# A change to a kernel

A Trainium2 kernel in Tile. Each change is traced through the code before it is run; then its result is given, and at the end why.

## The inputs

From the reference program:

~~~python
D_MODEL = 1024
BATCH = 1
SEQ = 1024
DEPTH = 2
N_MIXERS = 2
HEAD_DIM_A = 64
DIL_GROUPS = ((128, 1), (512, 4), (2048, 16))
HEADS_PER_GROUP_A = 6
N_HEADS_A = HEADS_PER_GROUP_A * len(DIL_GROUPS)
WIDTH_A = N_HEADS_A * HEAD_DIM_A
N_BUCKETS = 32
T5_MAX_DISTANCE = 1024
N_HEADS_B = 16
QK_NOPE_DIM = 64
QK_ROPE_DIM = 32
V_HEAD_DIM = 64
Q_LORA_RANK = 256
KV_LORA_RANK = 128
WIDTH_B = N_HEADS_B * V_HEAD_DIM
IN_B = Q_LORA_RANK + KV_LORA_RANK + QK_ROPE_DIM + WIDTH_B
ROPE_THETA = 10000.0
Q_BLOCK = 128
DEPTH_A = (DEPTH + N_MIXERS - 1) // N_MIXERS
DEPTH_B = DEPTH // N_MIXERS
DEEPNORM_ALPHA = (2.0 * DEPTH) ** 0.25
DEEPNORM_BETA = (8.0 * DEPTH) ** -0.25
LN_EPS = 1e-5
RMS_EPS = 1e-6
NEG_INF = -1e30
DA_HEADS = 4
DA_QK_DIM = 64
DA_V_DIM = 2 * DA_QK_DIM
DA_ROT_DIM = DA_QK_DIM // 4
ROPE_THETA_2 = 500000.0
RET_HEADS = 4
RET_QK_DIM = 32
RET_V_DIM = 2 * RET_QK_DIM
RET_THETA = 10000.0
RET_CHUNK = 128
POOL_GROUPS = 4
POOL_DIM = 64
IN_WIDTH = 2560
D_FF = 2816
def setup_inputs(seed=0):
    out = dict(first_inputs(seed))
    for name, value in second_inputs(seed + 1).items():
        if name != "x":
            out[name + "_2"] = value
    return out
def setup_inputs(seed=0):
    import zlib
    import numpy as np
    out = dict(_drawn_inputs(seed))
    spreads = {}
    factors = {'rel_bias': 8.0, 'ada_b': 8.0, 'b_q_norm': 8.0, 'b_w_uq': 7.866, 'b_kv_norm': 8.0}
    for name, (base, spread) in spreads.items():
        noise = np.random.default_rng([zlib.crc32(name.encode()), seed]).standard_normal(out[name].shape)
        drawn = base * np.exp(spread * noise) if base else spread * noise
        out[name] = __import__('jax').numpy.asarray(drawn.astype(out[name].dtype))
    for name, factor in factors.items():
        out[name] = (out[name] * factor).astype(out[name].dtype)
    return out
~~~

## The kernel

This version passes the check below. Parts that the changes do not touch are left out, as marked.

~~~python
import itertools
import math
from contextlib import ExitStack, contextmanager
import numpy as np
import concourse.bass as bass
import concourse.bacc as bacc
import concourse.tile as tile
from concourse import bass_utils, mybir
from concourse.masks import make_identity
F32 = mybir.dt.float32
F32R = mybir.dt.float32r
I32 = mybir.dt.int32
AF = mybir.ActivationFunctionType
OP = mybir.AluOpType
# ... lines 15 to 17 left out
P = 128
S = 1024
D = 1024
NT = 8
KT = 8
NEG = -1e30
WA = 1152
DILS = (1, 4, 16)
ALPHA = 4.0 ** 0.25
HB = 16
IN_B = 1440
DFF = 2816
NCT = DFF // P
def host_constants():
# ... lines 32 to 34 left out
    for g, dil in enumerate(DILS):
        for i in range(512):
            off = i - 255
            if abs(off) > 64:
                oh[32, g, i] = 1.0
                continue
# ... lines 41 to 86 left out
class UT:
    def __init__(self, k, name):
        self.hi = [k.ut.tile([P, 4, KT, P], F32R, tag=f"uh{h}", name=f"uh{h}_{name}") for h in range(2)]
        self.lo = [k.ut.tile([P, 4, KT, P], F32R, tag=f"ul{h}", name=f"ul{h}_{name}") for h in range(2)]
    def rhs(self, part, half, kt):
        return (self.hi if part == 0 else self.lo)[half][:, :, kt, :]
    def lhs(self, part, t, kt):
        return (self.hi if part == 0 else self.lo)[t // 4][:, t % 4, kt, :]
class Pools:
    def __init__(self, rest, tags):
        self.rest, self.tags = rest, tags
    def tile(self, shape, dtype, **kw):
        return self.tags.get(kw.get("tag"), self.rest).tile(shape, dtype, **kw)
class TagPool:
    def __init__(self, k, ctx, name, bufs, side):
        self.k, self.ctx, self.name, self.bufs, self.side, self.pools = k, ctx, name, bufs, side, {}
    def reserve(self, *tags):
        for t in tags:
            self.pools[t] = self.k.pool(self.ctx, f"{self.name}_{t}", bufs=self.bufs, side=self.side)
    def tile(self, shape, dtype, **kw):
        t = kw.get("tag") or kw["name"]
        if t.startswith("dconst"):
            return self.pools["dconst"].tile(shape, dtype, **kw)
        if t not in self.pools:
            self.reserve(t)
        return self.pools[t].tile(shape, dtype, **kw)
PASSES = ((1, 0), (0, 0), (0, 1))
class Kern:
    def __init__(self, nc, tc, ins, out):
# ... lines 116 to 118 left out
        self.pin = False
        self.ps = Pools(None, {})
    def mm(self, *args, **kw):
        ins = self.nc.tensor.matmul(*args, **kw)
        if self.pin:
            self.tc.keep_in_program_order(ins)
    def tr(self, *args):
        ins = self.nc.tensor.transpose(*args)
        if self.pin:
            self.tc.keep_in_program_order(ins)
    def nm(self, s):
        self.n += 1
        return f"{s}_{self.n}"
    def pool(self, ctx, name, bufs=1, space=None, side="left"):
        kw = {} if space is None else {"space": space}
# ... lines 134 to 136 left out
    def tags(self, ctx, name, bufs=1, side="left"):
# ... lines 138 to 142 left out
    def pp(self, tag, bufs, shape=None):
        return self.ps.tile(shape or [P, 512], F32, tag=tag, bufs=bufs, name=self.nm(tag))
    def raw(self, shape=None):
        return self.wr.tile(shape or [P, 1024], F32, tag="wr", bufs=5, name=self.nm("wr"))
    def split(self, hi, lo, src, scale=None):
        nc = self.nc
        if scale is None:
# ... lines 150 to 154 left out
    def wsplit(self, hi, lo, raw, eng=None, cut=1):
        self.nc.vector.tensor_copy(hi, raw)
        n = hi.shape[-1] // cut
        for c in range(cut):
            cs = slice(c * n, (c + 1) * n)
            (eng or self.nc.gpsimd).tensor_tensor(lo[..., cs], raw[..., cs], hi[..., cs].bitcast(F32), OP.subtract)
    def bcast_load(self, dst, row):
        self.nc.sync.dma_start(dst, row.partition_broadcast(P))
    def load_w(self, pool, w, c0, n, kts=KT, tag="w", bufs=None, dve=0, cut=1):
        nc = self.nc
        step = min(kts, max(1, 1024 // n))
        res = []
        kw = {} if bufs is None else {"bufs": bufs}
        for k0 in range(0, kts, step):
            m = min(step, kts - k0)
            r = self.raw([P, step, n])
            nc.sync.dma_start(r[:, :m], w[k0 * P:(k0 + m) * P, c0:c0 + n].rearrange("(k p) n -> p k n", p=P))
            hi = pool.tile([P, step, n], F32R, tag=tag + "h", name=self.nm(tag + "h"), **kw)
            lo = pool.tile([P, step, n], F32R, tag=tag + "l", name=self.nm(tag + "l"), **kw)
            eng = nc.vector if dve and (k0 // step) % dve == 0 else nc.gpsimd
            self.wsplit(hi[:, :m], lo[:, :m], r[:, :m], eng, cut)
            res += [(hi[:, j], lo[:, j]) for j in range(m)]
        return res
    def gemm_T(self, w, ut, out, cols=slice(0, P)):
# ... lines 179 to 190 stand in the diff
        for kt in range(kts):
            for a, b in PASSES:
                self.mm(ps, lhs(b, kt), w[kt][a][:, cols], start=(m == 0), stop=(m == 3 * kts - 1))
                m += 1
    def transposes(self, dst, src, n):
        for k in range(n):
            self.tr(dst[:, k], src[:, k * P:(k + 1) * P], self.ident)
    def to_T(self, src, ut, t):
        for h in range(2):
            ps = self.pp("t", 2, [P, 4, P])
            self.transposes(ps, src[:, h * 512:(h + 1) * 512], 4)
            ks = slice(h * 4, h * 4 + 4)
            self.split(ut.hi[t // 4][:, t % 4, ks], ut.lo[t // 4][:, t % 4, ks], ps)
    def rsqrt(self, y, v, pool, src=None, mul=1.0, eps=0.0):
        nc = self.nc
        t = pool.tile(list(v.shape), F32, tag="rs", bufs=4, name=self.nm("rs"))
        yi = y.bitcast(I32)
        if src is not None:
            nc.vector.tensor_scalar(v, src, mul, eps, OP.mult, OP.add)
        nc.vector.tensor_scalar(yi, v.bitcast(I32), 1, None, OP.arith_shift_right)
        if v.shape[-1] == 1 and len(v.shape) == 2:
            m = pool.tile(list(v.shape), F32, tag="rs2", bufs=4, name=self.nm("rs"))
            nc.vector.tensor_scalar(m, v, -0.5, None, OP.mult)
            nc.vector.tensor_scalar(yi, yi, -1, 0x5F3759DF, OP.mult, OP.add)
            for _ in range(3):
                nc.vector.scalar_tensor_tensor(t, y, y, m, OP.mult, OP.mult)
                nc.vector.scalar_tensor_tensor(y, t, 1.5, y, OP.add, OP.mult)
            return
        nc.vector.tensor_scalar(yi, yi, -1, 0x5F3759DF, OP.mult, OP.add)
        for _ in range(3):
            nc.vector.tensor_tensor(t, y, y, OP.mult)
            nc.vector.scalar_tensor_tensor(t, t, -0.5, v, OP.mult, OP.mult)
            nc.vector.scalar_tensor_tensor(y, t, 1.5, y, OP.add, OP.mult)
    def silu2(self, out, src, tmp):
        self.nc.scalar.activation(tmp, src, AF.Tanh, scale=0.5)
        self.nc.vector.scalar_tensor_tensor(out, tmp, 1.0, src, OP.add, OP.mult)
# ... lines 227 to 234 left out
    def setup(self, ctx):
# ... lines 236 to 238 left out
        self.ut = self.pool(ctx, "ut")
        self.dr = self.pool(ctx, "dram", space=DRAM)
        self.ident = self.cp.tile([P, P], F32, name="ident")
        make_identity(nc, self.ident)
        self.xs = [self.dr.tile([S, D], F32, name=f"xs{j}") for j in range(2)]
        self.modd = self.dr.tile([4, 1024], F32, name="modd")
    def transposed_columns(self, dst, rows_ap, nrow, pool):
        nc = self.nc
        t = pool.tile([nrow, P], F32, tag="tc", bufs=2, name=self.nm("tc"))
        nc.sync.dma_start(t, rows_ap)
        ps = self.pp("t", 2)
        self.tr(ps[:, :nrow], t, self.ident[:nrow, :nrow])
        nc.vector.tensor_copy(dst, ps[:, :nrow])
    def phase_A(self, x_in):
        nc, i = self.nc, self.i
        with ExitStack() as ctx:
            self.wp = self.tags(ctx, "wp", bufs=3)
            ut = UT(self, "a")
            cs = self.cp.tile([P, KT], F32, name="cs")
            tvd = self.dr.tile([18, 512], F32, name="tvd")
            tbd = self.dr.tile([18, P, 512], F32, name="tbd")
            with ExitStack() as c0:
                tp = self.tags(c0, "a0", side="right")
                self.psum(c0, "txm")
                c8 = tp.tile([P, KT], F32, name="c8")
                self.transposed_columns(c8, i["c"].rearrange("o (k p) -> (o k) p", p=P), KT, tp)
                self.silu2(cs, c8, cs)
                nc.vector.tensor_scalar(cs, cs, 0.5, None, OP.mult)
                xT = tp.tile([P, KT, S], F32, name="xT")
# ... lines 268 to 278 left out
                self.ones = self.cp.tile([P, 1], F32, name="ones")
                nc.vector.memset(self.ones, 1.0)
                mc = tp.tile([P, 16], F32, name="mc")
                self.transposed_columns(mc, i["ada_b"][0, 0:2048].rearrange("(k p) -> k p", p=P), 16, tp)
                nc.vector.tensor_scalar(mc[:, 8:], mc[:, 8:], 1.0, None, OP.add)
                cz = tp.tile([P, KT + 1, 256], F32, name="cz")
                nc.gpsimd.memset(cz, 0.0)
                for kt in range(KT + 1):
                    nc.gpsimd.tensor_copy(cz[:, kt, ::17], (cs[:, kt:kt + 1] if kt < KT else self.ones).to_broadcast([P, 16]))
                acc = tp.tile([P, 2, 1024], F32, name="acc")
                mp = self.pp("m", 1, [16, P])
                self.ready[0] = self.load_w(self.wp, i["a_w_in"][0], 0, P)
                def add_rows(j, kt, src, start=False, stop=False):
                    for q in range(8):
                        c = j * 8 + q
                        self.mm(mp, cz[:, kt, c * 16:c * 16 + 16], src[:, q * P:(q + 1) * P],
                                         start=start and c == 0, stop=stop and c == 15)
                KD = 6
                for kt in range(KT):
                    for j in range(2):
                        r = self.raw()
                        nc.sync.dma_start(r, i["ada_w"][0, kt * P:(kt + 1) * P, j * 1024:(j + 1) * 1024])
                        if kt >= KD:
                            add_rows(j, kt, r, kt == KD)
                        elif kt == 0:
                            nc.vector.tensor_scalar(acc[:, j], r, cs[:, 0:1], None, OP.mult)
                        else:
                            nc.vector.scalar_tensor_tensor(acc[:, j], r, cs[:, kt:kt + 1], acc[:, j], OP.mult, OP.add)
                for j in range(2):
                    add_rows(j, KT, acc[:, j], stop=True)
                row = tp.tile([16, P], F32, name="row")
                nc.vector.tensor_copy(row, mp)
                mt = self.pp("t", 2)
                self.tr(mt[:, :16], row, self.ident[:16, :16])
                nc.vector.tensor_tensor(mc, mc, mt[:, :16], OP.add)
                for kt in range(KT):
                    xm = tp.tile([P, S], F32, tag="xt", bufs=4, name=self.nm("xm"))
                    nc.vector.tensor_scalar(xm, xT[:, kt], mc[:, 8 + kt:9 + kt], mc[:, kt:kt + 1], OP.mult, OP.add)
                    for h in range(2):
                        hs = slice(h * 512, (h + 1) * 512)
# ... lines 319 to 328 left out
                tvs = []
                for g in range(3):
                    ps = self.pp("x", 4)
                    self.mm(ps[:6, :], rb[:, g * 6:(g + 1) * 6], oh[:, g, :], start=True, stop=True)
                    tvs.append(tp.tile([6, 512], F32, tag="tv", bufs=3, name=self.nm("tv")))
                    nc.vector.tensor_copy(tvs[g], ps[:6, :])
                for g in range(3):
                    nc.sync.dma_start(tvd[g * 6:(g + 1) * 6, :], tvs[g])
                    nc.sync.dma_start(tbd[g * 6:(g + 1) * 6],
                                      tvd[g * 6:(g + 1) * 6, None, :].to_broadcast([6, P, 512]))
            self.psum(ctx, "tg")
            c1 = ExitStack()
            self.psum(c1, "", "so")
            ag = self.tags(ctx, "ag")
            lp = Pools(self.tags(c1, "al", side="right"), {t: ag for t in ("sg", "wb", "xs", "o")})
            yT = self.dr.tile([WA, S], F32, name="yTa")
            std = self.dr.tile([3, S, 12], F32, name="std")
            wtd = self.dr.tile([3, 3, 2, S], F32, name="wtd")
            parts = [([3 * g + hp for g in range(3)], yT.rearrange("(g h p) n -> h g p n", g=3, p=P)[hp])
# ... lines 348 to 405 stand in the diff
        nc = self.nc
        c0 = g * 384 + hp * P
        w = self.load_w(self.wp, w_in, 3 * WA + c0, P)
# ... lines 409 to 459 stand in the diff
        c0 = g * 384 + hp * P
        def perm(ap):
            return ap.rearrange("p (i d) -> p d i", d=dil)
        def flat(ap):
            return ap.rearrange("p (d i) -> p d i", d=dil)
        hl = S // dil // 2
        halves = [slice(0, hl), slice(hl, 2 * hl)]
        out = res[hp * 3 + g] = []
        def project(wc, evac):
# ... lines 469 to 477 stand in the diff
                out.append((t, None))
                copy = nc.scalar.copy if nme == "q" else nc.vector.tensor_copy
                yield from project(wc, lambda h, ps: copy(flat(t)[:, :, halves[h]], ps))
            else:
                hi = lp.tile([P, S], F32R, tag=nme + "h", bufs=2, name=self.nm(nme + "h"))
                lo = lp.tile([P, S], F32R, tag=nme + "l", bufs=2, name=self.nm(nme + "l"))
                out.append((hi, lo))
                yield from project(wc, lambda h, ps: self.split(flat(hi)[:, :, halves[h]], flat(lo)[:, :, halves[h]], ps))
        vt = lp.tile([P, S], F32, tag="vt", bufs=1, name=self.nm("vt"))
        yield from project(2 * WA, lambda h, ps: nc.scalar.copy(flat(vt)[:, :, halves[h]], ps))
        vh = lp.tile([P, NT, P], F32R, tag="vh", bufs=2, name=self.nm("vh"))
        vl = lp.tile([P, NT, P], F32R, tag="vl", bufs=2, name=self.nm("vl"))
        out.append((vh, vl))
        for h in range(2):
            tp = self.pp("t", 2, [P, 4, P])
            self.transposes(tp, vt[:, h * 512:(h + 1) * 512], 4)
            self.split(vh[:, h * 4:h * 4 + 4], vl[:, h * 4:h * 4 + 4], tp)
        yield
    def dil_batches(self, lp, hp, g, tbd, std, qkv, os):
# ... lines 497 to 499 left out
        def perm(ap):
            return ap.rearrange("p (i d) -> p d i", d=dil)
        def flat(ap):
            return ap.rearrange("p (d i) -> p d i", d=dil)
        o = os[hp, g] = lp.tile([P, S], F32, tag="o", bufs=3, name=self.nm("o"))
        class Head:
            def __init__(self, a):
                self.a, self.r0 = a, a * 64
                T = lp.tile([P, 384], F32, tag="T", bufs=2, name=kern.nm("T"))
                src = tbd[g * 6 + hp * 2 + a]
# ... lines 510 to 514 left out
                if g == 0:
                    bat.append((64, 128, [(0, 0, 64), (960, 896, 0)], [T[0:64, 128:256], T[0:64, 64:192]]))
                    for j0 in (1, 3, 5, 7):
                        js = [j for j in (j0, j0 + 1) if j < 8]
                        bat.append((128, 256, [(128 * j - 64, 128 * j - 128, 128 * j) for j in js], [T[:, 64:320]]))
                elif g == 1:
                    for qt in range(2):
                        bs = T[:, 128:384] if qt == 0 else T[:, 0:256]
                        for ph in (0, 2):
                            bat.append((128, 256, [(p * 256 + qt * P, p * 256, p * 256 + qt * P)
                                                   for p in (ph, ph + 1)], [bs]))
                else:
                    for j0 in (0, 4):
                        bat.append((128, 128, [(j * P, j * P, j * P) for j in range(j0, j0 + 4)], [T[:, 128:256]]))
# ... lines 529 to 532 left out
                self.jobs = []
                for n, b in enumerate(bat):
                    self.jobs.append(Job(self, col, n == len(bat) - 1, *b))
                    col += len(b[2])
            def finish(self):
# ... lines 538 to 542 left out
                else:
                    nc.scalar.mul(perm(orow), flat(ops[:64, :]), 0.5)
                for sidx, tl_ in ((0, nmx), (1, sm)):
                    c = a * 6 + g * 2 + sidx
                    dst = std[hp]
# ... lines 548 to 559 left out
        class Job:
# ... lines 561 to 563 left out
            def scores(self):
                rows, wd, tl, bias, col, hd = self.rows, self.wd, self.tl, self.bias, self.col, self.head
                (qh, ql), (kh, kl) = qkv[:2]
                rs = slice(hd.r0, hd.r0 + 64)
                nb = len(tl)
                sp = kern.pp("s", 2, [P, 512 // wd, wd])
                for j, (q0, k0, _) in enumerate(tl):
                    if g == 2:
                        kern.mm(sp[:rows, j, :], qh[rs, q0:q0 + rows], kh[rs, k0:k0 + wd], start=True, stop=True)
                    else:
                        for n, (x, y) in enumerate(((ql, kh), (qh, kh), (qh, kl))):
                            kern.mm(sp[:rows, j, :], x[rs, q0:q0 + rows], y[rs, k0:k0 + wd],
                                    start=(n == 0), stop=(n == 2))
                xs = self.xs = lp.tile([P, 512 // wd, wd], F32, tag="xs", bufs=3, name=kern.nm("xs"))
                if len(bias) == 1:
                    nc.vector.scalar_tensor_tensor(xs[:rows, :nb], sp[:rows, :nb], 0.125,
                                                   bias[0][:, None, :].to_broadcast([rows, nb, wd]),
                                                   OP.mult, OP.add)
                else:
                    for j in range(nb):
                        nc.vector.scalar_tensor_tensor(xs[:rows, j], sp[:rows, j], 0.125, bias[j],
                                                       OP.mult, OP.add)
                nc.vector.tensor_reduce(hd.nmx[:rows, col:col + nb], xs[:rows, :nb], AX.X, OP.max, negate=True)
                for j in range(nb):
                    nc.scalar.activation(xs[:rows, j], xs[:rows, j], AF.Exp, bias=hd.nmx[:rows, col + j:col + j + 1],
                                         accum_out=hd.sm[:rows, col + j:col + j + 1])
            def transpose(self):
                rows, nb, nblk = self.rows, len(self.tl), self.nblk
                tp = kern.pp("t", 2, [P, 4, P])
                for j in range(nb):
                    for b in range(nblk):
                        kern.tr(tp[:, j * nblk + b, :rows], self.xs[:rows, j, b * P:(b + 1) * P],
                                kern.ident[:rows, :rows])
                self.ph = lp.tile([P, 4, P], F32R, tag="pth", bufs=2, name=kern.nm("pth"))
                self.pl = lp.tile([P, 4, P], F32R, tag="ptl", bufs=2, name=kern.nm("ptl"))
                m = nb * nblk
                kern.split(self.ph[:, :m, :rows], self.pl[:, :m, :rows], tp[:, :m, :rows])
            def values(self):
                hd, rows, nblk = self.head, self.rows, self.nblk
                vh, vl = qkv[2]
                if hd.ops is None:
                    hd.ops = kern.pp("o", 1, [P, 1024])
                vs = slice(hd.r0, hd.r0 + 64)
                for j, (q0, k0, op) in enumerate(self.tl):
                    n = 0
                    for b in range(nblk):
                        kb = k0 // P + b
                        for x, y in ((vl, self.ph), (vh, self.ph), (vh, self.pl)):
                            kern.mm(hd.ops[:64, op:op + rows], x[:, kb, vs], y[:, j * nblk + b, :rows],
                                    start=(n == 0), stop=(n == 3 * nblk - 1))
                            n += 1
                if self.last:
                    hd.finish()
# ... lines 617 to 628 stand in the diff
        nc.scalar.activation(e, e, AF.Exp)
        for g in range(3):
            nc.vector.tensor_tensor(z[:, :, :, g], e[:, :, :, g], st[:, :, :, g, 1], OP.mult)
        nc.vector.tensor_reduce(zz, z, AX.X, OP.add)
        nc.vector.reciprocal(zz, zz)
        for g in range(3):
            nc.vector.tensor_tensor(z[:, :, :, g], e[:, :, :, g], zz, OP.mult)
        for g in range(3):
            for a in range(2):
                nc.sync.dma_start(wtd[hp, g, a, :].rearrange("(t p) -> p t", p=P), z[:, :, a, g])
    def rope_pairs(self, eng, a, b, cos, sin, pool, shp):
        t = [pool.tile(shp, F32, tag=f"rp{j}", bufs=2, name=self.nm("rp")) for j in range(4)]
        eng.tensor_tensor(t[0], a, cos, OP.mult)
        eng.tensor_tensor(t[1], b, sin, OP.mult)
        eng.tensor_tensor(t[3], a, sin, OP.mult)
        eng.tensor_tensor(t[2], b, cos, OP.mult)
        eng.tensor_tensor(a, t[0], t[1], OP.subtract)
        eng.tensor_tensor(b, t[2], t[3], OP.add)
    def phase_B(self, ut):
        nc, i = self.nc, self.i
        w_in = i["b_w_in"][0]
        sgd = self.dr.tile([1024, S], F32, name="sgd")
        yT = self.dr.tile([1024, S], F32, name="yTb")
        rd = self.dr.tile([HB, S], F32, name="rdb")
        with ExitStack() as ctx:
# ... lines 654 to 656 left out
            lat = [rp.tile([P, 3, S], F32R, name=self.nm("lat")) for _ in range(2)]
            kbuf = [[kp.tile([96, S], F32R, name=self.nm("kb")) for _ in range(2)] for _ in range(4)]
            rope = kp.tile([P, NT, 2, 16], F32, name="rope32")
            nc.sync.dma_start(rope, i["k_rope32"])
            with ExitStack() as c1:
                gp = self.tags(c1, "b1g", bufs=2)
                c0 = ExitStack()
                lp = self.tags(c0, "b1", side="right")
# ... lines 665 to 668 left out
                w = self.load_w(lp, w_in, 0, 416, tag="wb", bufs=4)
                for t in range(NT):
                    ps = self.pp("n", 2)
                    self.gemm_N(ps[:, :416], w, slice(0, 416), lambda b, kt: ut.lhs(b, t, kt))
# ... lines 673 to 676 left out
                    for j, (a, n) in enumerate(((0, 256), (256, 128))):
                        nc.scalar.activation(junk[:, :n], ps[:, a:a + n], AF.Square, accum_out=ss[:, j:j + 1])
                        nc.vector.tensor_scalar(ss[:, j:j + 1], ss[:, j:j + 1], 1.0 / n, 1e-6, OP.mult, OP.add)
                    self.rsqrt(rr, ss, lp)
                    for j, (a, n) in enumerate(((0, 256), (256, 128))):
# ... lines 682 to 688 left out
                    self.tr(tp[:32, 3, :], c[:, 384:416], self.ident)
                    ts = slice(t * P, (t + 1) * P)
                    self.split(lat[0][:, :, ts], lat[1][:, :, ts], tp[:, :3])
                    self.split(kbuf[0][0][64:96, ts], kbuf[0][1][64:96, ts], tp[:32, 3])
                c0.close()
                for j in range(8):
                    ps = [self.pp("g", 4) for _ in range(2)]
                    self.gemm_T(self.load_w(gp, w_in, 416 + j * P, P), ut, ps)
                    sg = gp.tile([P, S], F32, tag="sg", bufs=1, name=self.nm("sg"))
                    for h in range(2):
                        th = gp.tile([P, 512], F32, tag="th", bufs=2, name=self.nm("th"))
                        self.silu2(sg[:, h * 512:(h + 1) * 512], ps[h], th)
                    nc.sync.dma_start(sgd[j * P:(j + 1) * P, :], sg)
# ... lines 702 to 704 left out
            yb = yT.rearrange("(k p) n -> k p n", p=P)
# ... lines 706 to 710 left out
            with ExitStack() as c2:
                tail = self.mla_heads(c2, cr, lat, kbuf, rope, sgd, yT, rd, begin_tail)
        return self.tail_finish(ct, tail, parts[1:], i["b_w_out"][0], self.xs[0], 1)
    def mla_heads(self, ctx, cr, lat, kbuf, rope, sgd, yT, rd, begin_tail):
        nc, i = self.nc, self.i
        lp = self.tags(ctx, "b2")
# ... lines 717 to 721 left out
        def quad_w(qd):
            wq = self.load_w(qp_, w_uq, qd * 384, 384, 2, tag="wq", dve=qd == 0)
            qr = qp_.tile([P, NT, 4, 96], F32, tag="qr", bufs=1, name=self.nm("qr"))
            r = self.raw([P, 4, 2, 64])
# ... lines 726 to 731 left out
        def quad_q(qd, t, ps):
            qr, _, _, wq = quad[qd]
            self.gemm_N(ps[:, :384], wq, slice(0, 384), lambda b, kt: lat[b][:, kt, t * P:(t + 1) * P], 2)
# ... lines 735 to 738 left out
        def quad_v(qd, t, ps):
            _, wv, vt, _ = quad[qd]
            ps = ps[:, :256].rearrange("p (h e) -> p h e", h=4)
            for n, (a, b) in enumerate(PASSES):
                self.mm(ps, lat[b][:, 2, t * P:(t + 1) * P], wv[a][:, 1], start=(n == 0), stop=(n == 2))
            self.split(vt[:, t, :, 0:64], vt[:, t, :, 64:128], ps)
        def pair_k(qd, pr, half):
            wv = quad[qd][1]
            hs = slice(half * 512, (half + 1) * 512)
            ps = self.pp("g", 1)
            for n, (a, b) in enumerate(PASSES):
                self.mm(ps, wv[a][:, 0, pr * 2:pr * 2 + 2], lat[b][:, 2, hs], start=(n == 0), stop=(n == 2))
# ... lines 751 to 753 left out
        def pair_o(j):
            sg = lp.tile([P, S], F32, tag="sgb", bufs=1, name=self.nm("sg"))
            nc.sync.dma_start(sg, sgd[j * P:(j + 1) * P, :])
            pair[j] = (sg, lp.tile([P, S], F32, tag="ob", bufs=2, name=self.nm("o")))
        def head_qT(head, h):
# ... lines 759 to 762 left out
            for t in range(4):
                self.tr(ps[:96, t, :], quad[head // 4][0][:, h * 4 + t, head % 4, :], self.ident)
            self.split(qh[:, h * 4:h * 4 + 4], ql[:, h * 4:h * 4 + 4], ps[:96], scale)
        stats, probs, outs, vps = {}, {}, {}, {}
        def scores(n):
# ... lines 768 to 773 left out
            for half in range(2):
                hs = slice(half * 512, (half + 1) * 512)
                for m, (x, y) in enumerate(((ql, kh), (qh, kh), (qh, kl))):
                    self.mm(sp[:, hs], x[:, t, :], y[:, hs], start=(m == 0), stop=(m == 2))
# ... lines 778 to 782 left out
        def transpose(n):
            qp = n // 2
            if n % 2 == 0:
                outs[qp] = self.ut.tile([P, 2, KT, 256], F32R, tag=("uh0", "ul0")[qp % 2], name=self.nm("pt"))
            pt, pe = outs[qp], probs.pop(n)
            qs = slice(n % 2 * P, (n % 2 + 1) * P)
            for h in range(2):
                tp = self.pp("t", 2, [P, 4, P])
                self.transposes(tp, pe[:, h * 512:(h + 1) * 512], 4)
                ks = slice(h * 4, h * 4 + 4)
                self.split(pt[:, 0, ks, qs], pt[:, 1, ks, qs], tp)
        def values(qp, part):
# ... lines 795 to 797 left out
            if part == 0:
                vps[0] = self.pp("v", 1)[:, :256]
            ps = vps[0]
            for k in range(part * 4, part * 4 + 4):
                if k == 0:
                    self.mm(ps, vt[:, k, hq, :], pt[:, 0, k, :], start=True, stop=False)
                self.mm(ps[:64], vt[:, k, hq, 0:64], pt[:, 1, k, :], start=False, stop=False)
                if k:
                    self.mm(ps, vt[:, k, hq, :], pt[:, 0, k, :], start=False, stop=(k == KT - 1))
            if part == 0:
# ... lines 808 to 810 left out
            qs = slice(qp % 4 * 256, (qp % 4 + 1) * 256)
            nc.vector.tensor_tensor(o[a * 64:(a + 1) * 64, qs], ps[:64], tmp, OP.add)
        def finish(head):
            sm = stats.pop(head)
# ... lines 815 to 817 left out
            if head % 2:
                j = head // 2
                sg, o = pair.pop(j)
                rb = self.raw()
                for b in range(2):
                    nc.sync.dma_start(rb[b * 64:(b + 1) * 64, :], rd[j * 2 + b].partition_broadcast(64))
                nc.gpsimd.tensor_tensor(sg, sg, rb, OP.mult)
                nc.gpsimd.tensor_tensor(o, o, sg, OP.mult)
                nc.sync.dma_start(yT[j * P:(j + 1) * P, :], o)
# ... lines 827 to 834 left out
        self.pin = True
        for n in range(NQ + 4):
# ... lines 837 to 843 left out
            more = head + 2 < HB and qd * 4 + 4 < HB
            if more and s == 0:
                quad_w(qd + 1)
            if more and 1 <= s < 9:
# ... lines 848 to 850 left out
            if more and 0 <= s < 8:
# ... lines 852 to 860 left out
            if more and s in (9, 10):
                pair_k(qd + 1, 0, s - 9)
            if more and s in (11, 12):
# ... lines 864 to 866 left out
        self.pin = False
        return tail
    def tail_weights(self, pool, w_out, kts, gate, eng):
        nc = self.nc
        w = {}
        for n, kt in enumerate(kts):
            r = self.raw()
            nc.sync.dma_start(r, w_out[kt * P:(kt + 1) * P, :])
            eng.tensor_tensor(r, r, gate, OP.mult)
            w[kt] = [pool.tile([P, D], F32R, tag="wo", bufs=2 * len(kts), name=self.nm("wo")) for _ in range(2)]
            self.wsplit(w[kt][0], w[kt][1], r, nc.vector if n % 2 and eng is nc.vector else None)
        return w
    def tail_begin(self, ctx, parts, w_out, layer, eng):
        pool = self.tags(ctx, "fe", side="right")
        if layer == 0:
            self.psum(ctx, "", "y")
        gate = self.raw()
        self.bcast_load(gate, self.modd[0] if layer == 0 else self.modd[3])
        w = self.tail_weights(pool, w_out, [k for ks, _ in parts for k in ks], gate, eng)
        return pool, gate, w, parts
    def tail_finish(self, ctx, early, late, w_out, x_res, layer):
        nc, i = self.nc, self.i
        ut = UT(self, f"n{layer}")
        xd = self.xs[layer]
        ep, gate, w, first = early
        with ctx:
            lp = self.tags(ctx, "ft")
            self.psum(ctx, "t", "y" if layer else "")
            w.update(self.tail_weights(lp, w_out, [k for ks, _ in late for k in ks], gate, nc.vector))
            kts = len(w)
            gb = lp.tile([P, 4 - layer, D], F32, name=self.nm("gb"))
            self.bcast_load(gb[:, 0], i["ln_g"][layer])
            self.bcast_load(gb[:, 1], i["ln_b"][layer])
            if layer == 0:
                self.bcast_load(gb[:, 2], self.modd[2])
                self.bcast_load(gb[:, 3], self.modd[1])
                tmp = lp.tile([P, D], F32, tag="z", bufs=1, name=self.nm("z"))
                nc.vector.tensor_tensor(tmp, gb[:, 1], gb[:, 2], OP.mult)
                nc.vector.tensor_tensor(gb[:, 3], gb[:, 3], tmp, OP.add)
# ... lines 906 to 908 left out
            for t in range(NT):
                xt = self.raw()
# ... lines 911 to 913 left out
                for pool, parts in ((ep, first), (lp, late)):
                    m = sum(len(ks) for ks, _ in parts)
                    b = 2 if pool is ep else 1
# ... lines 917 to 920 left out
                    for ks, rows in parts:
                        m = slice(c, c + len(ks))
                        nc.sync.dma_start(yr[:, m], rows[:, :, t * P:(t + 1) * P].rearrange("k p n -> p k n"))
                        nc.scalar.copy(yh[:, m], yr[:, m])
                        eng = nc.gpsimd if pool is ep and layer else nc.vector
                        eng.tensor_tensor(yl[:, m], yr[:, m], yh[:, m].bitcast(F32), OP.subtract)
                        for kt in ks:
                            for a, b in PASSES:
                                for h in range(2):
                                    hs = slice(h * 512, (h + 1) * 512)
                                    self.mm(ps[:, hs], (yh, yl)[b][:, c], w[kt][a][:, hs],
                                                     start=(n == 0), stop=(n == 3 * kts - 1))
# ... lines 933 to 935 left out
                nc.vector.scalar_tensor_tensor(z, xt, ALPHA, ps, OP.mult, OP.add)
                st = lp.tile([P, 2, 6], F32, tag="bn", bufs=2, name=self.nm("bn"))
                for h in range(2):
                    nc.vector.bn_stats(st[:, h, :], z[:, h * 512:(h + 1) * 512])
                mv = lp.tile([P, 2], F32, tag="mv", bufs=2, name=self.nm("mv"))
                nc.vector.bn_aggr(mv, st)
# ... lines 942 to 944 left out
                if layer == 0:
# ... lines 946 to 950 left out
                if layer == 0:
                    nc.vector.tensor_tensor(u, z, gb[:, 2], OP.mult)
                    nc.vector.tensor_tensor(u, u, gb[:, 3], OP.add)
                    nc.gpsimd.tensor_tensor(xt, z, gb[:, 0], OP.mult)
                    nc.gpsimd.tensor_tensor(xt, xt, gb[:, 1], OP.add)
                else:
                    nc.vector.tensor_tensor(xt, z, gb[:, 0], OP.mult)
                    nc.vector.tensor_tensor(xt, xt, gb[:, 1], OP.add)
# ... lines 959 to 963 left out
    def phase_mix(self, l, ut, x_res):
        nc, i = self.nc, self.i
        w_in = i["w_in_2"][l]
        mixd = self.dr.tile([S, 1024], F32, name=f"mixd{l}")
        with ExitStack() as ctx:
            cw = ExitStack()
            wn = self.tags(cw, "wn", side="right")
            dp = self.tags(ctx, "dae")
            dp.reserve("dv0", "dv1", "dc", "rp0", "rp1", "rp2", "rp3", "dconst")
            self.psum(cw, "tg")
            c1 = ExitStack()
            self.psum(c1, "", "xsv")
            self.retention(self.tags(c1, "rt"), dp, wn, l, ut, w_in, mixd)
# ... lines 977 to 980 left out
            def begin_tail():
                w = self.load_w(wn, i["w_out_2"][l, 512:], 0, 1024, 3, bufs=3, cut=4)
                y0 = self.raw([P, 2, 512])
                nc.sync.dma_start(y0, mixd[:2 * P, 512:].rearrange("(t p) n -> p t n", p=P))
                raws = {}
                for kt in (7, 0):
                    raws[kt] = self.raw()
                    nc.sync.dma_start(raws[kt], i["w_out_2"][l, kt * P:(kt + 1) * P])
                return w, y0, raws, []
            def more_tail(early, t):
                _, y0, _, ys = early
# ... lines 992 to 995 left out
                ys.append((yy[:, 0], yy[:, 1]))
            early = self.diff_attention(dp, wn, l, ut, w_in, mixd, late_pool, begin_tail, more_tail)
        return self.mix_tail(cw, early, l, mixd, x_res)
    def pool_mixer(self, lp, us, pooled, sums, l, mixd):
# ... lines 1000 to 1009 left out
        for ti in range(2):
# ... lines 1011 to 1013 left out
            for j, w_ in enumerate((1, 2) if ti == 0 else (1, 2, 4, 8)):
                r0 = 64 if w_ == (2, 8)[ti] else 0
                nx = sums[:, ti, j % 2]
                nc.vector.tensor_tensor(nx[r0:, w_:], cur[r0:, w_:], cur[r0:, :S - w_], OP.add)
                nc.vector.tensor_copy(nx[r0:, :w_], cur[r0:, :w_])
                lev.append(nx)
                cur = nx
            po = pooled[:, ti]
            for h, sm in ((0, lev[-2]), (1, lev[-1])):
                rs = slice(h * 64, (h + 1) * 64)
# ... lines 1024 to 1035 left out
    def retention(self, lp, dp, wn, l, ut, w_in, mixd):
# ... lines 1037 to 1042 left out
        sg = lp.tile([P, NT, 256], F32, name="rsg")
# ... lines 1044 to 1071 left out
        for half in range(2):
# ... lines 1073 to 1079 left out
        for t in range(NT):
            th = lp.tile([P, 256], F32, tag="rth", bufs=2, name=self.nm("rth"))
# ... lines 1082 to 1096 left out
        for t in range(NT):
# ... lines 1098 to 1130 left out
            st = lp.tile([P, 4, 6], F32, tag="rbn", bufs=2, name=self.nm("rbn"))
# ... lines 1132 to 1147 left out
    def diff_attention(self, dp, wn, l, ut, w_in, mixd, late_pool, begin_tail, more_tail):
# ... lines 1149 to 1178 left out
        lp = late_pool()
        wq, raw_qk, qs, ks, ex, pt, oas = {}, {}, {}, {}, {}, {}, {}
        def load_qk(h):
            wq[h] = []
            for k0 in (0, 4):
                r = self.raw([P, 4, 256])
                for j in range(2):
                    c0 = j * 512 + h * P
# ... lines 1187 to 1222 left out
        def scores(n, m):
            h, t = divmod(n, NT)
            W = (t + 1) * P
# ... lines 1226 to 1232 left out
            for c0 in range(0, W, 512):
                c1 = min(W, c0 + 512)
                cs = slice(c0, c1)
# ... lines 1236 to 1240 left out
            es.append(lp.tile([P, S], F32, tag=f"de{m}", bufs=3 - 2 * m, name=self.nm("de")))
            nc.scalar.activation(es[m][:, :W], sp[:, :W], AF.Exp, bias=nm, accum_out=sm[:, m:m + 1])
            if m:
                nc.vector.reciprocal(rs[:, 0:2], sm)
                nc.vector.scalar_tensor_tensor(rs[:, 2:3], sm[:, 0:1], rs[:, 1:2], lam[:, 0:1], OP.mult, OP.mult)
                for c0 in range(0, W, 512):
                    cs = slice(c0, min(W, c0 + 512))
# ... lines 1248 to 1290 left out
        self.pin = True
# ... lines 1292 to 1314 left out
        self.pin = False
# ... lines 1316 to 1328 left out
    def mix_tail(self, ctx, early, l, mixd, x_res):
        nc, i = self.nc, self.i
        ut = UT(self, f"m{l}")
        w_early, _, raws, ys = early
        xd = self.dr.tile([S, D], F32, name=f"xm{l}")
        with ctx:
# ... lines 1335 to 1356 left out
            def product(ps, t, h):
                y = yy.pop((t, h))
                n = 0
                for kt in range(4 * h, 4 * h + 4):
                    for a, b in PASSES:
                        for c in range(2):
                            cs = slice(c * 512, (c + 1) * 512)
# ... lines 1364 to 1395 left out
    def phase_mlp(self, l, ut, x_res, last):
        nc, i = self.nc, self.i
        G = 2
        w_up, w_dn = i["w_up_2"][l], i["w_down_2"][l]
        xd = None if last else self.dr.tile([S, D], F32, name=f"xf{l}")
        with ExitStack() as ctx:
            self.wp = self.tags(ctx, "wpm", bufs=4, side="right")
            lp = self.tags(ctx, "ml")
            cw = self.cw[l]
            self.psum(ctx, "t", "g")
            y = lp.tile([P, NT, D], F32, tag="y", name=self.nm("yacc"))
            groups = [(g, G) for g in range(0, NCT - 4, G)] + [(NCT - 4, 4)]
            for g0, G in groups:
# ... lines 1409 to 1432 left out
                for t in range(NT):
                    for h in range(2):
                        cs = slice(h * 512, (h + 1) * 512)
# ... lines 1436 to 1491 left out
        ut, xd = k.phase_A(ins["x"][0])
# ... lines 1493 to 1495 left out
        ut, xd = k.phase_B(ut)
# ... lines 1497 to 1517 left out
~~~

## The check

Each version is built for the chip and then run in the instruction-level simulator with its race detector on. The run must end, and the outputs must be finite and agree with the reference within bounds. A version can fail by a data race, a semaphore race, a deadlock, NaN or inf, wrong values, a read of memory that it has not written, or a refusal by the build. The simulator fills memory that was never written with NaN and refuses most reads of bytes that still belong to an earlier tile. Tile gives a tile its slot at its first write; tiles of one tag take their slots in the order in which the code first writes them, while other ready work may be reordered; a deadlock over slots is found when the kernel is built.

## Change 1, to the kernel above

~~~diff
--- before.py
+++ after.py
@@ -179,12 +179,11 @@
         nc = self.nc
         for half in range(2):
             self.gemm_T_half(w, ut, half, out[half], cols)
-    def gemm_T_half(self, w, ut, half, ps, cols=slice(0, P)):
-        n = 0
-        for kt in range(KT):
-            for a, b in PASSES:
-                self.mm(ps, w[kt][a][:, cols], ut.rhs(b, half, kt), start=(n == 0), stop=(n == 3 * KT - 1))
-                n += 1
+    def gemm_T_half(self, w, ut, half, ps, cols=slice(0, P), kts=range(KT)):
+        for kt in kts:
+            for n, (a, b) in enumerate(PASSES):
+                self.mm(ps, w[kt][a][:, cols], ut.rhs(b, half, kt), start=(kt == 0 and n == 0),
+                        stop=(kt == KT - 1 and n == 2))
     def gemm_N(self, ps, w, cols, lhs, kts=KT):
         nc = self.nc
         m = 0
@@ -348,58 +347,56 @@
                      for hp in range(3)]
             w_in = i["a_w_in"][0]
             groups = [(hp, g) for hp in range(3) for g in range(3)]
-            qkv = {}
-            fills = {j: self.dil_project(lp, ut, w_in, *groups[j], qkv) for j in range(9)}
+            qkv, os = {}, {}
+            fills = [self.dil_project(lp, ut, w_in, *grp, qkv) for grp in groups]
+            gates = {grp: self.dil_gate(lp, ut, w_in, *grp, os, wtd, yT) for grp in groups}
+            self.pin = True
             for _ in fills[0]:
                 pass
-            mods = {0: (0, 2), 1: (1, 0), 2: (1, 1), 4: (1, 2)}
-            conv = self.load_conv(lp)
-            self.pin = True
-            os, pend = {}, []
-            def step(job):
+            mods = self.mod_jobs(lp, cs, ((0, 2), (1, 0), (1, 1), (1, 2)))
+            more, pend = [], []
+            def fill(n):
+                while n and more:
+                    if next(more[0], self) is self:
+                        more.pop(0)
+                    else:
+                        n -= 1
+            def step(job, n):
                 if job:
                     job.scores()
                 if pend:
                     pend[0].transpose()
-                yield
+                fill(n)
                 if pend:
                     pend.pop().values()
                 if job:
                     pend.append(job)
             for j, (hp, g) in enumerate(groups):
                 jobs = self.dil_batches(lp, hp, g, tbd, std, qkv[j], os)
-                more = [fills[j + 1]] if j < 8 else []
-                if hp and g == 0:
-                    more = [self.dil_gate(lp, ut, w_in, hp - 1, gg, os, wtd, yT) for gg in range(3)] + more
-                if j == 3:
-                    more.append(conv)
-                steps = {0: 7, 1: 7, 2: 7, 3: 21, 6: 13}.get(j, 7 if j < 8 else 0)
-                more = itertools.chain(*more)
+                more += [gates[hp - 1, gg] for gg in range(3)] if hp and g == 0 else []
+                more += [fills[j + 1]] if j < 8 else [gates[2, 0], gates[2, 1]]
+                pieces = 4 * len(more) + 9 * (j < 8)
                 done = 0
-                acc = self.mod_sum(lp, cs, *mods[j]) if j in mods else None
                 for m, job in enumerate(jobs):
+                    n = pieces * (m + 1) // len(jobs) - done
                     if m == 0 and hp and g == 0:
-                        for _ in step(job):
-                            pass
+                        step(job, 0)
                         self.dil_weights(lp, hp - 1, std, wtd)
-                        continue
-                    for _ in step(job):
-                        while done * len(jobs) < steps * (m + 1):
-                            next(more, None)
-                            done += 1
-                for _ in more:
-                    pass
-                if acc is not None:
-                    self.mod_row(lp, acc, *mods[j])
-            for _ in step(None):
-                pass
+                        fill(n)
+                    else:
+                        step(job, n)
+                    done += n
+                    next(mods, None)
+                if j < 8:
+                    fill(100)
+            step(None, 0)
             self.dil_weights(lp, 2, std, wtd)
             self.pin = False
             c1.close()
             ct = ExitStack()
             tail = self.tail_begin(ct, parts[:2], i["a_w_out"][0], 0, nc.vector)
             for g in range(3):
-                for _ in self.dil_gate(lp, ut, w_in, 2, g, os, wtd, yT):
+                for _ in gates[2, g]:
                     pass
         return self.tail_finish(ct, tail, parts[2:], i["a_w_out"][0], x_in, 0)
     def dil_gate(self, lp, ut, w_in, hp, g, os, wtd, yT):
@@ -409,51 +406,54 @@
         ps = [self.pp("g", 2) for _ in range(2)]
         sg = lp.tile([P, S], F32, tag="sg", bufs=2, name=self.nm("sg"))
         for h in range(2):
-            self.gemm_T_half(w, ut, h, ps[h])
-            th = lp.tile([P, 512], F32, tag="xs", bufs=3, name=self.nm("th"))
-            self.silu2(sg[:, h * 512:(h + 1) * 512], ps[h], th)
-            yield
+            for k0 in (0, 4):
+                self.gemm_T_half(w, ut, h, ps[h], kts=range(k0, k0 + 4))
+                if k0:
+                    th = lp.tile([P, 512], F32, tag="xs", bufs=3, name=self.nm("th"))
+                    self.silu2(sg[:, h * 512:(h + 1) * 512], ps[h], th)
+                yield
         wb = lp.tile([P, S], F32, tag="wb", bufs=1, name=self.nm("wb"))
         for a in range(2):
             nc.sync.dma_start(wb[a * 64:(a + 1) * 64, :], wtd[hp, g, a, :].partition_broadcast(64))
         nc.vector.tensor_tensor(sg, sg, wb, OP.mult)
         nc.gpsimd.tensor_tensor(sg, sg, os[hp, g], OP.mult)
         nc.sync.dma_start(yT[c0:c0 + P, :], sg)
-    def load_conv(self, lp):
-        i = self.i
+    def mod_jobs(self, lp, cs, jobs):
+        nc, i = self.nc, self.i
+        for slot, (layer, part) in enumerate(jobs):
+            acc = lp.tile([P, 1024], F32, tag="macc", name=self.nm("macc"))
+            for kt in range(KT):
+                r = self.raw()
+                nc.sync.dma_start(r, i["ada_w"][layer, kt * P:(kt + 1) * P, part * 1024:(part + 1) * 1024])
+                if kt == 0:
+                    nc.vector.tensor_scalar(acc, r, cs[:, 0:1], None, OP.mult)
+                else:
+                    nc.vector.scalar_tensor_tensor(acc, r, cs[:, kt:kt + 1], acc, OP.mult, OP.add)
+                yield
+            yield
+            ab = self.raw([1, 1024])
+            nc.sync.dma_start(ab, i["ada_b"][layer, None, part * 1024:(part + 1) * 1024])
+            for q in range(2):
+                qs = slice(q * 512, (q + 1) * 512)
+                ps = self.pp("t", 2)
+                self.mm(ps[:1], self.ones, acc[:, qs], start=True, stop=True)
+                if part == 1:
+                    nc.vector.scalar_tensor_tensor(ab[:, qs], ps[:1], 1.0, ab[:, qs], OP.add, OP.add)
+                else:
+                    nc.vector.tensor_tensor(ab[:, qs], ps[:1], ab[:, qs], OP.add)
+            nc.sync.dma_start(self.modd[slot, None, :], ab)
         self.cw = []
         for l in range(2):
             cw = self.cp.tile([P, 4, 2 * NCT], F32, name=f"cw{l}")
             self.cw.append(cw)
             for j in range(4):
                 row = i["conv_w_2"][l, j] if j < 3 else i["conv_b_2"][l]
-                self.transposed_columns(cw[:, j], row.rearrange("(c p) -> c p", p=P), 2 * NCT, lp)
+                t = self.raw([2 * NCT, P])
+                nc.sync.dma_start(t, row.rearrange("(c p) -> c p", p=P))
                 yield
-    def mod_sum(self, lp, cs, layer, part):
-        nc, i = self.nc, self.i
-        acc = lp.tile([P, 1024], F32, tag="wb", bufs=1, name=self.nm("macc"))
-        for kt in range(KT):
-            r = self.raw()
-            nc.sync.dma_start(r, i["ada_w"][layer, kt * P:(kt + 1) * P, part * 1024:(part + 1) * 1024])
-            if kt == 0:
-                nc.vector.tensor_scalar(acc, r, cs[:, 0:1], None, OP.mult)
-            else:
-                nc.vector.scalar_tensor_tensor(acc, r, cs[:, kt:kt + 1], acc, OP.mult, OP.add)
-        return acc
-    def mod_row(self, lp, acc, layer, part):
-        nc, i = self.nc, self.i
-        ab = lp.tile([1, 1024], F32, tag="sg", bufs=2, name=self.nm("mab"))
-        nc.sync.dma_start(ab, i["ada_b"][layer, None, part * 1024:(part + 1) * 1024])
-        for q in range(2):
-            qs = slice(q * 512, (q + 1) * 512)
-            ps = self.pp("t", 2)
-            self.mm(ps[:1], self.ones, acc[:, qs], start=True, stop=True)
-            if part == 1:
-                nc.vector.scalar_tensor_tensor(ab[:, qs], ps[:1], 1.0, ab[:, qs], OP.add, OP.add)
-            else:
-                nc.vector.tensor_tensor(ab[:, qs], ps[:1], ab[:, qs], OP.add)
-        slot = {(0, 2): 0, (1, 0): 1, (1, 1): 2, (1, 2): 3}[(layer, part)]
-        nc.sync.dma_start(self.modd[slot, None, :], ab)
+                ps = self.pp("t", 2)
+                self.tr(ps[:, :2 * NCT], t, self.ident[:2 * NCT, :2 * NCT])
+                nc.vector.tensor_copy(cw[:, j], ps[:, :2 * NCT])
     def dil_project(self, lp, ut, w_in, hp, g, res):
         nc = self.nc
         dil = DILS[g]
@@ -469,9 +469,11 @@
             w = self.ready.pop(wc + c0, None) or self.load_w(self.wp, w_in, wc + c0, P)
             for h in range(2):
                 ps = self.pp("g", 2)
-                self.gemm_T_half(w, ut, h, ps)
-                evac(h, perm(ps))
-                yield
+                for k0 in (0, 4):
+                    self.gemm_T_half(w, ut, h, ps, kts=range(k0, k0 + 4))
+                    if k0:
+                        evac(h, perm(ps))
+                    yield
         for nme, wc in (("q", 0), ("k", WA)):
             if g == 2:
                 t = lp.tile([P, S], F32, tag=nme + "h", bufs=2, name=self.nm(nme + "f"))
@@ -617,12 +619,11 @@
         return [job for a in range(2) for job in Head(a).jobs]
     def dil_weights(self, lp, hp, std, wtd):
         nc = self.nc
-        st = lp.tile([P, NT, 2, 3, 2], F32, tag="st", bufs=1, name=self.nm("st"))
+        wb = lp.tile([P, S], F32, tag="wb", bufs=1, name=self.nm("st"))
+        st = wb[:, 0:96].rearrange("p (t a g s) -> p t a g s", t=NT, a=2, g=3)
         nc.sync.dma_start(st, std[hp].rearrange("(t p) (a g s) -> p t a g s", p=P, a=2, g=3))
-        mn = lp.tile([P, NT, 2], F32, tag="st1", bufs=1, name=self.nm("st1"))
-        e = lp.tile([P, NT, 2, 3], F32, tag="st2", bufs=1, name=self.nm("st2"))
-        z = lp.tile([P, NT, 2, 3], F32, tag="st3", bufs=1, name=self.nm("st3"))
-        zz = lp.tile([P, NT, 2], F32, tag="st4", bufs=1, name=self.nm("st4"))
+        mn, zz = (wb[:, c:c + 16].rearrange("p (t a) -> p t a", a=2) for c in (96, 112))
+        e, z = (wb[:, c:c + 48].rearrange("p (t a g) -> p t a g", a=2, g=3) for c in (128, 176))
         nc.vector.tensor_reduce(mn, st[:, :, :, :, 0], AX.X, OP.min)
         for g in range(3):
             nc.vector.tensor_tensor(e[:, :, :, g], mn, st[:, :, :, g, 0], OP.subtract)
~~~

### Trace

1. Hunks in order.
 a. `gemm_T_half` takes `kts`; start and stop now depend on `kt` and `n`. It writes PSUM tag "g".
 b. The `phase_A` loop: `fills` is a list, `gates` is a dict of nine generators, `mods` is one generator. `step` is a plain function with `fill(n)`. For j = 8, `gates[2, 0]` and `gates[2, 1]` join `more`.
 c. `dil_gate`: four yields in place of two; tags "sg", "xs", "wb", DRAM `wtd` and `yT`.
 d. `mod_jobs` replaces `load_conv`, `mod_sum` and `mod_row`; new tag "macc", tag "wr" rows, PSUM "t", DRAM `modd`, `cw`.
 e. `dil_project`: half-width pieces.
 f. `dil_weights`: views inside one "wb" tile in place of five small tiles.

2. `gemm_T_half`. First trip `kts=range(0,4)`: start is true only at kt 0, n 0. Second trip `range(4,8)`: stop is true only at kt 7, n 2. That makes 24 matmuls in one group, the same order as before. Between the two halves a yield lets scores and transposes run, but they use tags "s", "t" and "o". Does some other `first_mm` clear this group's bits? The Trainium skill's PSUM page makes that clearing bank-wide, but each tile of "g" is [P, 512] F32, a whole 2 KiB bank, and PSUM tiles are padded to a bank. It closes.

3. `fill`. `next(more[0], self) is self` is true only on exhaustion, since the generators yield None; then the entry is popped and n is not reduced. Note what this means: the code after a generator's last yield runs at the call that returns the sentinel, and this happens as soon as another piece is wanted.

4. Piece counts. `dil_project` yields 3 × 2 × 2 + 1 = 13; `dil_gate` yields 4. `pieces = 4 * len(more) + 9 * (j < 8)`: one fill gives 13, three gates and a fill give 25, and j = 8 gives 8. For j < 8, `fill(100)` drains all of it, so `qkv[j + 1]` is complete when `dil_batches` reads it. `more` is empty at the start of each j.

5. Gates for hp 0 and 1. At j = 3, m = 0: `step(job, 0)` runs `pend.pop().values()`, whose job is the last of j = 2, so `finish` writes the last `std[0]` rows. Then `dil_weights(lp, 0, std, wtd)` writes `wtd[0]`, and only then `fill(n)`. The gate tail's read of `wtd[0, g]` comes after its writer. j = 6 repeats this with hp 1. These close.

6. Gates for hp 2, by hand. j = 8 is hp 2, g 2. Batches for g = 2 are `for j0 in (0, 4)`, two per head, so four jobs. `pieces` = 8, so n = 2 on each of the four trips (8·1//4 − 0, 8·2//4 − 2, and so on).
 - m = 0: `hp and g == 0` is false, so `step(job, 2)`: gate (2,0) yields its first and second piece.
 - m = 1: gate (2,0) yields its third and fourth.
 - m = 2: the first `next(more[0], self)` resumes gate (2,0) after its fourth yield. It runs `nc.sync.dma_start(wb[a * 64:(a + 1) * 64, :], wtd[hp, g, a, :].partition_broadcast(64))` with hp = 2, g = 0, then the two multiplies and the store to `yT`. Then the sentinel is returned, the gate is popped, and gate (2,1) yields twice.
 - m = 3: gate (2,1) yields its third and fourth, and its tail stays pending.

7. Question: who has written `wtd[2, 0]` by then? The only writer in the printed code is `nc.sync.dma_start(wtd[hp, g, a, :]...` in `dil_weights`. The calls are hp 0 (at j = 3), hp 1 (at j = 6) and `self.dil_weights(lp, 2, std, wtd)`, which stands after the loop and after `step(None, 0)`. `wtd` is `self.dr.tile([3, 3, 2, S], ...)`, with a separate region for each hp, so rows of hp 0 and 1 do not supply it. The read comes before the write in program order; Tile then orders the later write after this read, which preserves the wrong order. Nor could it be filled sooner: `std[2]` still lacks group 2's last head, whose `finish` runs in `step(None, 0)`.

8. Does the later loop repair it? `for _ in gates[2, g]: pass` finds gate (2,0) exhausted, so it does nothing. Gate (2,1) runs its tail there, after `dil_weights(lp, 2, ...)`, correctly, and gate (2,2) runs whole. So only gate (2,0) is damaged: 128 rows of `yT`, from c0 = 0·384 + 2·128 = 256.
 Those rows are used: `parts[2]` covers hp 2 for g = 0 to 2, and `tail_finish` loads them. `wtd` is an internal DRAM tile, and its unwritten bytes hold NaN in the simulator.

9. `mod_jobs`. Yields: 4 × (8 + 1) + 8 = 44, so 45 calls finish it. Jobs per hp: 10 + 8 + 4 = 22, 66 in all, with one `next(mods, None)` each, so it is exhausted during hp 2, before `tail_begin` reads `modd`. Slots 0 to 3 match the old dictionary. In each slot `acc` is fully written at kt = 0; the matmul of `self.ones` by `acc` fills `ps[:1]` before the vector engine reads it; `ab` is loaded before its add. "macc" has one buffer and its last reader, the matmul, precedes the next slot's first write. This closes.

10. Conv rows. `t = self.raw([2 * NCT, P])` is [44, 128], loaded before the yield, transposed into `ps[:, :44]` with `ident[:44, :44]`. `raw` has five slots and the held tile is consumed at the next job. This closes.

11. `dil_weights` views. st takes columns 0 to 95 (8·2·3·2 = 96), mn 96 to 111, zz 112 to 127, e 128 to 175, z 176 to 223: disjoint. The DMA writes st, the reduce writes mn, and e, z and zz have writers before their reads in the printed lines. Being one "wb" tile with one buffer, the next gate's `wb` waits for it; the DMAs of z to `wtd` are already issued, so no cycle.

12. Tag "xs" (three buffers): a fill runs after `transpose` has consumed the pending job's tile, so the current job's tile and `th` fit. "sg" has two buffers and gates are sequential. Space: "macc" adds 4 KiB while the five small tiles and possibly "tc" leave; the total cannot be formed.

13. Weighing. The read of `wtd[2, 0]` before any writer is certain on every schedule, because the dependency tracking fixes program order. No race is implied, as Tile orders the two. The consequence is NaN in the final product, but the first event is the read of memory never written. A forecast of failure by such a read, with NaN as its visible form the nearest alternative.

Verdict before the run: it reads memory that it has not written, or goes out of bounds (chance of passing: 3 in 100).

### Result

The version produced NaN or inf.

~~~text
NonfiniteError: wtd_475 has 65536 nan elements, 100%
~~~

## Trying a fix

Steps 6 and 7 found this fault. The 65536 NaN elements are the 64 × 1024 of `wtd[hp, g, a, :].partition_broadcast(64)`, and `wtd_475` is that DRAM tile. The resumed tail of gate (2,0) reads it before `self.dil_weights(lp, 2, std, wtd)`. Both early gates need to stop at their fourth yield.

~~~diff
--- before.py
+++ after.py
@@ -375,5 +375,5 @@
                 jobs = self.dil_batches(lp, hp, g, tbd, std, qkv[j], os)
                 more += [gates[hp - 1, gg] for gg in range(3)] if hp and g == 0 else []
-                more += [fills[j + 1]] if j < 8 else [gates[2, 0], gates[2, 1]]
+                more += [fills[j + 1]] if j < 8 else [itertools.islice(gates[2, gg], 4) for gg in range(2)]
                 pieces = 4 * len(more) + 9 * (j < 8)
                 done = 0
~~~

Each slice ends after four yields without resuming its gate, so the eight pieces still fill j = 8. The later loop runs both tails after `dil_weights`. Gates (2,0) and (2,1) now hold both "sg" buffers, but gate (2,0) releases one before gate (2,2) writes its own; three "o" buffers hold the three groups of hp 2. The tile sizes are unchanged. The remaining risk is a fault that the early NaN hid in the later phases. Chance of passing: 90 in 100.

The patched version passed the check.

The run confirms that with both slices no NaN reaches the output and no deadlock over "sg" or "o" arises; the patched version was not run on a chip. The patch cures the fault and gives up no matmul piece. The eight pieces already leave gate (2,1) at its fourth yield, so its slice only guards. No run tested either slice alone.

## Why change 1 failed

The deciding rule comes from the code: a generator's tail runs on the call that exhausts it, and Tile keeps the program order of that read and the later write. That unwritten memory is NaN comes from the check's description. Before the change the hp 2 gates were first created after `self.dil_weights(lp, 2, std, wtd)`, so no tail could run early. A chip would give wrong values too: the load is issued before the store in the program, so it multiplies stale DRAM into `yT`.

The trace in hindsight. The verdict's kind was not the one reported: it said a read of unwritten memory, and the check said NaN or inf. Step 13 named that read first and expected NaN in the final product; the check reported NaN at the read itself. Step 1e's "half-width" is loose: what the change halves is the `kt` range of a piece, over the same 512 columns. Steps 6 and 7 decided the case and hold.

Step 12 rested on an unformed space total, and the job counts of steps 6 and 9 assume that the left-out lines add no batch. The fault does not turn on the count: with eight pieces in all, the fifth resumes gate (2,0) into its tail, before `step(None, 0)`. Step 10 did not count the "wr" tiles taken between a load and its transpose. The patched version keeps the `mod_jobs` and "wb" view code, so those doubts did not stop it in the simulator.

To carry over. When work after a generator's last yield depends on a later producer, check at which `next` call that tail runs, because asking for one more piece runs it even when the yields were all meant to be early work.
